# A change to a kernel

A Trainium2 kernel in Tile. Each change is traced through the code before it is run; then its result is given, and at the end why.

## The inputs

From the reference program:

~~~python
D_MODEL = 1024
BATCH = 1
SEQ = 2048
DEPTH = 2
GRID_W = 64
CTX_LEN = 256
N_GROUPS = 4
BRANCH_W = D_MODEL // N_GROUPS
D_MIX = N_GROUPS * BRANCH_W
HEAD_DIM = 64
EPS = 1e-6
ROPE_BASE = 10000.0
GLA_HEADS = BRANCH_W // HEAD_DIM
GLA_DV = HEAD_DIM
GLA_DK = HEAD_DIM // 2
GLA_RANK = 16
GLA_TAU = 16.0
GLA_CHUNK = 64
FNET_GROUPS = 4
FNET_GW = BRANCH_W // FNET_GROUPS
SWA_HEADS = BRANCH_W // HEAD_DIM
SWA_KV_HEADS = 2
SWA_GROUP = SWA_HEADS // SWA_KV_HEADS
SWA_WINDOW = 128
SWA_BLOCK = 128
NA_HEADS = BRANCH_W // HEAD_DIM
NA_KH_MAX = 8
NA_KW = 16
PROJ_WIDTH = (4 * GLA_HEADS * GLA_DK + 2 * GLA_RANK + 2 * BRANCH_W
              + 2 * BRANCH_W
              + 2 * BRANCH_W + 2 * SWA_KV_HEADS * HEAD_DIM
              + 4 * BRANCH_W)
kernel_name = "hybrid_parallel_group_flow_trunk"
_drawn_inputs = setup_inputs
def setup_inputs(seed: int = 0) -> dict:
    key = jax.random.key(seed)
    ks = jax.random.split(key, 20)
    def nrm(k, shape, s):
        return jax.random.normal(k, shape, jnp.float32) * s
    return {
        "x": nrm(ks[0], (BATCH, SEQ, D_MODEL), 1.0),
        "c": nrm(ks[1], (BATCH, D_MODEL), 1.0),
        "ctx": nrm(ks[2], (BATCH, CTX_LEN, D_MODEL), 1.0),
        "c_ctx": nrm(ks[3], (D_MODEL,), 1.0),
        "norm_w": 1.0 + nrm(ks[4], (DEPTH, D_MODEL), 0.02),
        "ada_w": nrm(ks[5], (DEPTH, D_MODEL, 3 * D_MODEL), 0.5 * D_MODEL ** -0.5),
        "ada_b": nrm(ks[6], (DEPTH, 3 * D_MODEL), 0.02),
        "w_in": nrm(ks[7], (DEPTH, D_MODEL, PROJ_WIDTH), D_MODEL ** -0.5),
        "w_out": nrm(ks[8], (DEPTH, D_MIX, D_MODEL), D_MIX ** -0.5),
        "gla_dec_w": nrm(ks[9], (DEPTH, 2, GLA_RANK, GLA_HEADS * GLA_DK), GLA_RANK ** -0.5),
        "gla_dec_b": nrm(ks[10], (DEPTH, 2, GLA_HEADS * GLA_DK), 0.5),
        "gla_out_norm": 1.0 + nrm(ks[11], (DEPTH, GLA_DV), 0.02),
        "fnet_w": nrm(ks[12], (DEPTH, BRANCH_W, BRANCH_W), BRANCH_W ** -0.5),
        "swa_q_norm": 1.0 + nrm(ks[13], (DEPTH, HEAD_DIM), 0.02),
        "swa_k_norm": 1.0 + nrm(ks[14], (DEPTH, HEAD_DIM), 0.02),
        "swa_sink": nrm(ks[15], (DEPTH, SWA_HEADS), 0.5),
        "na_q_norm": 1.0 + nrm(ks[16], (DEPTH, HEAD_DIM), 0.02),
        "na_k_norm": 1.0 + nrm(ks[17], (DEPTH, HEAD_DIM), 0.02),
        "na_rel_bias": nrm(ks[18], (DEPTH, NA_HEADS, 2 * NA_KH_MAX - 1, 2 * NA_KW - 1), 0.1),
    }
def setup_inputs(seed=0):
    import zlib
    import numpy as np
    out = dict(_drawn_inputs(seed))
    spreads = {}
    factors = {'ctx': 3.676,
     'norm_w': 8.0,
     'ada_b': 3.374,
     'gla_out_norm': 8.0,
     'swa_q_norm': 8.0,
     'swa_k_norm': 8.0,
     'swa_sink': 8.0,
     'na_q_norm': 8.0,
     'na_k_norm': 8.0,
     'na_rel_bias': 8.0}
    for name, (base, spread) in spreads.items():
        noise = np.random.default_rng([zlib.crc32(name.encode()), seed]).standard_normal(out[name].shape)
        drawn = base * np.exp(spread * noise) if base else spread * noise
        out[name] = __import__('jax').numpy.asarray(drawn.astype(out[name].dtype))
    for name, factor in factors.items():
        out[name] = (out[name] * factor).astype(out[name].dtype)
    return out
~~~

## The kernel

This version passes the check below. Parts that the changes do not touch are left out, as marked.

~~~python
from contextlib import ExitStack
import numpy as np
import concourse.bass as bass
import concourse.tile as tile
from concourse import mybir
F32 = mybir.dt.float32
F32R = mybir.dt.float32r
U8 = mybir.dt.uint8
I32 = mybir.dt.int32
AF = mybir.ActivationFunctionType
ALU = mybir.AluOpType
PSUM = bass.MemoryType.PSUM
AX = mybir.AxisListType
D = 1024
KB = 8
SUB = 256
NSUB = 9
# ... lines 18 to 21 left out
HPB = 3
# ... lines 23 to 29 left out
CG_COL = (0, 8, 24, 32)
CG_TYPE = (0, 1, 1, 2)
class Kern:
# ... lines 33 to 36 left out
        if self.dbg is not None and any(name.startswith(d) for d in self.dbg):
# ... lines 38 to 40 left out
    def build(self, upto=99):
        nc, tc, a = self.nc, self.tc, self.a
        with ExitStack() as ctx:
            self.const = ctx.enter_context(tc.tile_pool(name="const", bufs=1))
            self.hp = ctx.enter_context(tc.tile_pool(name="hp", bufs=HPB))
            self.wp = ctx.enter_context(tc.tile_pool(name="wp", bufs=2))
            self.xp = ctx.enter_context(tc.tile_pool(name="xp", bufs=2))
            self.ev = ctx.enter_context(tc.tile_pool(name="ev", bufs=2))
            self.sm = ctx.enter_context(tc.tile_pool(name="sm", bufs=4))
            self.pp = ctx.enter_context(tc.tile_pool(name="pp", bufs=2, space=PSUM))
            self.pS = ctx.enter_context(tc.tile_pool(name="pS", bufs=1, space=PSUM))
            self.pm = ctx.enter_context(tc.tile_pool(name="pm", bufs=2, space=PSUM))
            self.py = ctx.enter_context(tc.tile_pool(name="py", bufs=1, space=PSUM))
            self.ph = ctx.enter_context(tc.tile_pool(name="ph", bufs=1, space=PSUM))
            self.consts()
            self.trunk()
    def cload(self, name, shape, src, dt=F32):
# ... lines 58 to 60 left out
    def consts(self):
        nc, a = self.nc, self.a
        nc.scalar.preload_act_table_set("exp_and_others")
        self.idn = self.cload("idn", [128, 128], a["idn"])
        self.ucum = self.cload("ucum", [128, 2, 128], a["ucum"])
        self.lmask = self.const.tile([128, 8, 128], U8, name="lmask")
        lm = self.xp.tile([128, 8, 128], F32, tag="xa", name="lm")
# ... lines 68 to 76 left out
    def layer_consts(self, L):
        nc, a = self.nc, self.a
        def bc(name, n, bufs=1):
            t = self.const.tile([128, n], F32, name=f"{name}_{L}", tag=name, bufs=bufs)
            nc.sync.dma_start(t, a[name][L].rearrange("(o d) -> o d", o=1).to_broadcast([128, n]))
            return t
        self.wcq, self.wck = bc("wcq", 256), bc("wck", 128)
        self.wdq, self.wdk = bc("wdq", 256), bc("wdk", 256)
        for w in (self.wcq, self.wdq):
            nc.vector.tensor_scalar(out=w, in0=w, scalar1=0.125, scalar2=None, op0=ALU.mult)
        self.won = bc("won", 256)
        ns = self.nsink[L] = bc("sink", 4, 2)
# ... lines 89 to 95 stand in the diff
        csb = pool.tile([128, 2, D], F32, name="csb", tag="csb", bufs=1)
        for i, nm in enumerate(("c", "c_ctx")):
            nc.sync.dma_start(csb[:, i], a[nm].rearrange("(o d) -> o d", o=1).to_broadcast([128, D]))
        nc.scalar.activation(out=csb, in_=csb, func=AF.Silu)
        for part in parts:
            lo, n = (0, 16) if part == 0 else (16, 8)
            acc = self.const.tile([128, n, 2], F32, name=f"ada{L}", tag=f"ada{part}", bufs=2)
            ab = self.const.tile([128, n], F32, name=f"adab{L}", tag=f"adab{part}", bufs=2)
            nc.sync.dma_start(ab, a["ada_b"][L][:, lo:lo + n])
            for b in range(n):
                for c in range(2):
# ... lines 107 to 109 left out
                    for s in range(2):
                        j = pool.tile([128, 512], F32, tag="adaj", name="adaj", bufs=1)
                        nc.vector.tensor_tensor_reduce(out=j, in0=w, in1=csb[:, s, cc], scale=1.0,
                                                       scalar=acc[:, b, s:s + 1] if c else 0.0,
                                                       op0=ALU.mult, op1=ALU.add, accum_out=acc[:, b, s:s + 1])
            nc.vector.tensor_tensor(out=acc, in0=acc, in1=ab.rearrange("p (b o) -> p b o", o=1).to_broadcast([128, n, 2]), op=ALU.add)
            if part == 0:
                nw = self.const.tile([128, 8], F32, name=f"nw{L}", tag="nw", bufs=2)
                nc.sync.dma_start(nw, a["norm_w"][L])
                am = self.const.tile([128, 8, 2], F32, name=f"am{L}", tag="am", bufs=2)
                nc.vector.scalar_tensor_tensor(out=am, in0=acc[:, 8:16], scalar=1.0,
                                               in1=nw.rearrange("p (b o) -> p b o", o=1).to_broadcast([128, 8, 2]),
# ... lines 122 to 127 stand in the diff
        ms = self.sm.tile([128, n], F32, tag=f"ms{n}{tag}", name="ms")
        nc.vector.tensor_scalar(out=ms, in0=ss, scalar1=scale, scalar2=EPS, op0=ALU.mult, op1=ALU.add)
# ... lines 130 to 145 stand in the diff
        return hi, lo
    def mm3(self, out, ah, al, bh, bl):
        nc = self.nc
        for k in range(KB):
# ... lines 150 to 156 stand in the diff
        st = 1 if s == 0 else 0
        for t in range(2):
            c = slice(t * 128, t * 128 + 128)
            x = self.xp.tile([128, KB, 128], F32, tag="xa", name="x")
            nc.sync.dma_start(x, self.xsrc[L][s][:, :, c])
            sq = self.xp.tile([128, KB, 128], F32, tag="xb", name="sq", bufs=1)
            nc.scalar.activation(out=sq, in_=x, func=AF.Square)
            nc.gpsimd.tensor_tensor(out=sq[:, 0:4], in0=sq[:, 0:4], in1=sq[:, 4:8], op=ALU.add)
            p1 = self.ph.tile([128, 512], F32, tag="h", name="p1")
            for k in range(4):
                nc.tensor.matmul(p1[:, 0:1], sq[:, k], self.ocol, start=(k == 0), stop=(k == 3))
            rs = self.rstd(p1[:, 0:1], 1, 1.0)
            rb = self.sm.tile([128, 128], F32, tag="rb", name="rb", bufs=2)
            nc.vector.tensor_copy(out=rb, in_=rs.to_broadcast([128, 128]))
            nc.tensor.matmul(p1[:, 128:256], rb, self.idn, start=True, stop=True)
            nc.vector.tensor_tensor(out=x, in0=x, in1=p1[:, 128:256].rearrange("p (o c) -> p o c", o=1).to_broadcast([128, KB, 128]), op=ALU.mult)
            for k in range(KB):
                nc.vector.tensor_scalar(out=x[:, k], in0=x[:, k], scalar1=self.mod[L, "am"][:, k, st:st + 1],
# ... lines 175 to 180 stand in the diff
        hh, hl = h
        wh, wl = w
        if name in ("aqk", "ag", "bg", "cg", "dg"):
            ps = self.pp.tile([128, 2, SUB], F32, tag="p", name="ps")
            for b in range(2):
                c = slice(b * 128, b * 128 + 128)
                self.mm3(ps[:, b], lambda k: wh[:, k, c], lambda k: wl[:, k, c], lambda k: hh[:, k], lambda k: hl[:, k])
            e = self.ev.tile([128, 2, SUB], F32, tag="e", name="ev")
            if name == "aqk":
                nc.scalar.activation(out=e[:, 1], in_=ps[:, 0], func=AF.Copy, scale=32.0 ** -0.5)
# ... lines 191 to 205 stand in the diff
            c = slice(t * 128, t * 128 + 128)
            self.mm3(ps[:, t], lambda k: hh[:, k, c], lambda k: hl[:, k, c], lambda k: wh[:, k], lambda k: wl[:, k])
        e = self.ev.tile([128, 2, SUB], F32, tag="e", name="ev")
        if name in ("av", "bv"):
            nc.scalar.copy(e, ps)
            nc.sync.dma_start((self.sav if name == "av" else self.sbv)[s], e)
        elif name == "dv":
            nc.scalar.copy(e, ps)
# ... lines 214 to 223 left out
    def split_t(self, e, n, dst, s, grid=False):
# ... lines 225 to 229 left out
        hi = self.ev.tile([128, 2, 256], F32R, tag="sq", name="th")
        lo = self.ev.tile([128, 2, 256], F32R, tag="e", name="tl")
# ... lines 232 to 278 left out
    def gla_fast(self, L, s, head, pool):
        nc = self.nc
        full = not (s == 0 and L == 1)
        kq, av, sa = head
# ... lines 283 to 294 left out
        A = pool.tile([128, 2, SUB], F32, tag="A", name="A", bufs=2)
        B = pool.tile([128, 2, SUB], F32, tag="B", name="B", bufs=2)
# ... lines 297 to 302 left out
        for t in range(2):
            T = 2 * s + t
            c = slice(t * 128, t * 128 + 128)
            rec = pool.tile([128, 2, 256], F32, tag="rec", name="rec", bufs=3)
            pk = self.pm.tile([128, 512], F32, tag="m", name="pk")
            for d in range(2):
                nc.tensor.transpose(pk[:, d * 128:d * 128 + 128], A[:, d, c], self.idn)
            ktt = pool.tile([128, 2, 128], F32, tag="ktt", name="ktt", bufs=2)
            nc.scalar.copy(ktt, pk[:, 0:256].rearrange("p (d c) -> p d c", d=2))
            pu = self.pm.tile([128, 2, 256], F32, tag="m", name="pu")
            for d in range(2):
                nc.tensor.matmul(pu[:, d], ktt[:, d], av[:, t], start=True, stop=True)
            uf = pool.tile([128, 256], F32, tag="uf", name="uf", bufs=2)
            for d, o in ((0, uf), (1, rec[:, 1])):
# ... lines 317 to 329 stand in the diff
                    sfe = pool.tile([128, 256], F32, tag="sfe", name="sfe", bufs=2)
                    nc.vector.tensor_scalar(out=sfe, in0=self.sf, scalar1=ee[:, t, 0:1], scalar2=None, op0=ALU.mult)
                    nc.tensor.matmul(po[:, 0:256], B[:, 0, c], sfe, start=True, stop=True)
                for h in range(4):
                    hc = slice(h * 64, h * 64 + 64)
                    nc.tensor.matmul(po[:, hc], P[:, h], av[:, t, hc], start=(self.sf is None), stop=True, skip_group_check=True)
                nc.scalar.copy(rec[:, 0], po[:, 0:256])
            sf = self.const.tile([128, 256], F32, tag="sf", name="sf", bufs=2)
# ... lines 338 to 347 left out
            nc.sync.dma_start(self.so[T][:, 640:642], ee[:, 2 + t])
    def gla_heads(self, subs, pool, bufs=2):
        nc = self.nc
        sa = pool.tile([128, len(subs), 2, 256], F32, tag="sa", name="sa", bufs=1)
        sr = pool.tile([128, len(subs), 2, 256], F32, tag="sr", name="sr", bufs=1)
        out = []
        for i, s in enumerate(subs):
            kq = pool.tile([128, 2, SUB], F32, tag="kq", name="kq", bufs=bufs)
# ... lines 356 to 364 stand in the diff
            nc.scalar.activation(out=sa[:, i], in_=pz, func=AF.Abs)
            nc.vector.tensor_scalar(out=sr[:, i], in0=pz, scalar1=-1.0, scalar2=0.0, op0=ALU.mult, op1=ALU.max)
            out.append((kq, av, sa[:, i]))
        nc.scalar.activation(out=sa, in_=sa, func=AF.Exp, scale=-1.0)
        nc.scalar.activation(out=sa, in_=sa, func=AF.Ln, bias=1.0)
        nc.gpsimd.tensor_tensor(out=sa, in0=sa, in1=sr, op=ALU.add)
        return out
    def gla_slow(self, L, s, pool):
        nc = self.nc
        full = not (s == 0 and L == 1)
        kq, av, sa = self.gla_heads([s], pool, 1)[0]
# ... lines 376 to 401 left out
        for t in range(2):
            c = slice(t * 128, t * 128 + 128)
            rec = pool.tile([128, 2, 256], F32, tag="rec", name="rec", bufs=2)
# ... lines 405 to 418 left out
        for t in range(2):
            T = 2 * s + t
            rec, uf = recs[t]
            if full:
                P = self.gla_scores(ab, kq, t, pool)
# ... lines 424 to 443 left out
    def gla_levels(self, kq, cum, pool):
        nc = self.nc
        ab = pool.tile([128, 8, 2, SUB], F32, tag="ab", name="ab", bufs=1)
        for i, b in enumerate(LEVELS):
            cf = cum[:, 0].rearrange("p (n f b) -> p n f b", f=2, b=b)
            cb = cum[:, 1].rearrange("p (n f b) -> p n f b", f=2, b=b)
# ... lines 450 to 453 left out
            xa = x[:, 0].rearrange("p (n f b) -> p n f b", f=2, b=b)
# ... lines 455 to 468 left out
    def gla_scores(self, ab, kq, t, pool):
        nc = self.nc
        c = slice(t * 128, t * 128 + 128)
        P = pool.tile([128, 4, 128], F32, tag="P", name="P", bufs=1)
        for g in range(2):
            for h in range(4):
                r = slice(32 * h, 32 * h + 32)
                ps = self.pm.tile([128, 4, 128], F32, tag="m", name="psl")
# ... lines 477 to 490 left out
    def gla_guard(self, L):
# ... lines 492 to 502 left out
        with tc.If(ok < 1):
            with tc.tile_pool(name=f"gs{L}", bufs=1) as pool:
                self.sf = None
                for s in range(NSUB):
                    self.gla_slow(L, s, pool)
    def gla_bwd(self, L, pool):
        nc = self.nc
# ... lines 510 to 516 stand in the diff
                nc.sync.dma_start(rec[:, 256:512], self.so[T][:, 256:512])
                nc.sync.dma_start(rec[:, 640:642], self.so[T][:, 640:642])
            if full:
# ... lines 520 to 526 stand in the diff
                sq = pool.tile([128, 256], F32, tag="bsq", name="bsq", bufs=2)
                nc.scalar.activation(out=sq, in_=o, func=AF.Square)
                ss = self.sm.tile([128, 4], F32, tag="gss", name="gss")
                nc.vector.tensor_reduce(out=ss, in_=sq.rearrange("p (h d) -> p h d", d=64), op=ALU.add, axis=AX.X)
                rs = self.rstd(ss, 4, 1.0 / 64, "g")
                nc.gpsimd.tensor_tensor(out=o, in0=o, in1=self.won, op=ALU.mult)
                nc.vector.tensor_tensor(out=sq.rearrange("p (h d) -> p h d", d=64), in0=o.rearrange("p (h d) -> p h d", d=64),
                                        in1=rs.rearrange("p (h o) -> p h o", o=1).to_broadcast([128, 4, 64]), op=ALU.mult)
# ... lines 535 to 541 stand in the diff
            if sb is None:
                nc.vector.tensor_copy(out=s2, in_=rec[:, 256:512])
            else:
                nc.vector.scalar_tensor_tensor(out=s2, in0=sb, scalar=rec[:, 641:642], in1=rec[:, 256:512], op0=ALU.mult, op1=ALU.add)
            sb = s2
    def fnet(self, L, pool, ctx):
        nc, a = self.nc, self.a
        nk = 2 if ctx else 9
        wf = pool.tile([128, 2, 256], F32, tag="wf", name="wf", bufs=1)
        nc.sync.dma_start(wf, a["fnet_w"][L])
        cs64 = pool.tile([128, 2, 128], F32, tag="cs64", name="cs64", bufs=1)
# ... lines 553 to 559 stand in the diff
        XT = pool.tile([128, 2, 2, 9, 128], F32, tag="XT", name="XT", bufs=1)
        for cb in range(2):
            cc = slice(cb * 128, cb * 128 + 128)
            if ctx:
                v = pool.tile([128, 16, 128], F32, tag="v", name="v", bufs=1)
                nc.sync.dma_start(v[:, 0:2], self.sbv[0][:, :, cc])
                w = pool.tile([128, 16, 128], F32, tag="sd", name="sd", bufs=1)
                nc.vector.tensor_tensor(out=w[:, 0], in0=v[:, 0], in1=v[:, 1], op=ALU.add)
                nc.vector.tensor_tensor(out=w[:, 1], in0=v[:, 0], in1=v[:, 1], op=ALU.subtract)
# ... lines 569 to 599 stand in the diff
                if not ctx and lo < 8:
                    m0 = max(lo, 1)
                    nc.vector.tensor_tensor(out=yv[:, 16 - m0:16 - hi:-1, ::-1], in0=pa[0][:, m0 - lo:], in1=bs[:, m0 - lo:], op=ALU.subtract)
            if ctx:
                nc.sync.dma_start(self.y[L][1][0][:, ob], yT[:, 0:256])
            else:
                for s in range(1, 9):
                    nc.sync.dma_start(self.y[L][1][s][:, ob], yT[:, (s - 1) * 256:s * 256])
    def fft16(self, pool, cc):
# ... lines 609 to 613 left out
        sd = pool.tile([128, 16, 128], F32, tag="sd", name="sd", bufs=1)
# ... lines 615 to 671 left out
    def load_q(self, pool, src, n):
# ... lines 673 to 682 left out
        for q, st, ss in parts:
            for x in ss:
                for o in range(2):
                    self.nc.sync.dma_start(x[64 * o:64 * o + 64], src(d))
                d += 1
            self.nc.scalar.copy(q, st)
# ... lines 689 to 695 stand in the diff
    def attend(self, pool, qa, qb, h, kloc, nloc, kc, bias, nsink=None, split=False):
        nc = self.nc
        n, a0 = nloc + 256, 512 - nloc
        p = self.pS.tile([128, 1024], F32, tag="s", name="pse")
        for lo, hi, k in ((a0, 512, kloc), (512, 768, kc)):
            if hi > lo:
                nc.tensor.matmul(p[:, lo:hi], qa[:, h], k, start=True, stop=False)
                nc.tensor.matmul(p[:, lo:hi], qb[:, h], k, start=False, stop=True)
        S = pool.tile([128, 772], F32, tag="S", name="S", bufs=3)
        m = self.sm.tile([128, 4], F32, tag="am", name="am", bufs=6)
        so, pi = S[:, 0:n], p[:, a0:768]
        if split:
            so, pi = (x.rearrange("p (a b) -> p a b", a=2) for x in (so, pi))
        nc.vector.tensor_tensor_reduce(out=so, in0=pi, in1=bias, scale=-1.0, scalar=3e38 if nsink is None else nsink,
                                       op0=ALU.add, op1=ALU.min, accum_out=m[:, 0:1])
        w = n
        if nsink is not None:
            nc.gpsimd.tensor_copy(out=S[:, n:n + 1], in_=nsink)
# ... lines 714 to 728 stand in the diff
    def pipeline(self, items, lead=2, early=5):
        n = len(items)
        res = [None] * n
        for i in range(-early, n + lead):
            if i + early < n and items[i + early][0] is not None:
                items[i + early][0]()
            if 0 <= i < n:
                res[i] = items[i][1]()
            if i >= lead:
                items[i - lead][2](res[i - lead])
    def kv_tiles(self, pool, kt, vt, h0, t0, n):
# ... lines 740 to 742 left out
        if n:
            kst = pool.tile([128, 2, 1024], F32R, tag="kst", name="kst", bufs=2)
            self.load_k(pool, kst, kt, h0, t0, n)
        vc = pool.tile([128, 2, 2, 128], F32R, tag="vc", name="vc", bufs=1)
        for c in range(2):
            self.load_v(pool, vc[:, c], vt[c * 128:c * 128 + 128, h0 * 64:h0 * 64 + 128])
        return kc, vc, kst
    def head_out(self, pool, st, i, S, vs, out):
        nc = self.nc
        if i == 0:
# ... lines 753 to 759 stand in the diff
        nc.scalar.copy(half, py[64:128])
        nc.vector.tensor_tensor(out=half, in0=py[0:64], in1=half, op=ALU.add)
        hv = half.rearrange("p a (r c) -> p a r c", c=out.shape[-1])
        nc.gpsimd.tensor_tensor(out=out, in0=hv[:, 0], in1=hv[:, 1], op=ALU.add)
    def swa(self, L, pool, jobs):
# ... lines 765 to 767 left out
        lat = [j for j in jobs if j >= 0]
# ... lines 769 to 773 left out
        def front(j, h):
# ... lines 775 to 784 left out
            vs = [vc[:, c, g] for c in range(2)]
# ... lines 786 to 788 left out
            k0, k1 = (b0 - base) * 128, (b1 - base + 1) * 128
# ... lines 790 to 792 left out
            S = self.attend(pool, qa, qb, h, kst[:, g, k0:k1], k1 - k0, kc[:, g], bias, ns, j == 15)
# ... lines 794 to 803 left out
    def na(self, L, pool, rg):
# ... lines 805 to 812 left out
        def front(hp, cg, i):
            c0 = CG_COL[cg]
            kc, vc, kst = st[hp]
            if i == 0:
                st["q"] = self.load_q(pool, lambda d: grid[d].rearrange("(h d) a b c -> d h a b c", d=64)[:, 2 * hp:2 * hp + 2, rg, cg], 2)
                vs = []
                for n in range(ng):
                    vd = pool.tile([128, 2, 128], F32R, tag="vd", name="vd", bufs=10)
                    src = svd[256 + (r0 + 4 * n) * 64:256 + (r0 + 4 * n + 4) * 64].rearrange("(r c) d -> r c d", c=64)
# ... lines 822 to 830 left out
            kv = kst[:, i].rearrange("p (r c) -> p r c", c=64)[:, 0:r1 - r0, c0:c0 + 32]
            S = self.attend(pool, qa, qb, i, kv, nloc, kc[:, i], st["b", i][:, a0:768])
# ... lines 833 to 843 left out
    def na_ctx_rows(self, L, pool):
# ... lines 845 to 849 left out
        def front(hp, t, i):
            if i == 0:
                st["q"] = self.load_q(pool, lambda d: sqd[d].rearrange("(h d) t -> d h t", d=64)[:, 2 * hp:2 * hp + 2, t * 128:t * 128 + 128], 2)
            kc, vc, _ = st[hp]
# ... lines 854 to 863 left out
    def prep_mix(self, L, s):
        nc = self.nc
        hh = self.hp.tile([128, KB, SUB], F32R, tag="hh", name="mh")
        hl = self.hp.tile([128, KB, SUB], F32R, tag="hl", name="ml")
        for t in range(2):
            c = slice(t * 128, t * 128 + 128)
            g = self.xp.tile([128, KB, 128], F32, tag="xa", name="g")
            y = self.xp.tile([128, KB, 128], F32, tag="xb", name="y", bufs=1)
# ... lines 872 to 878 stand in the diff
        return hh, hl
    def out_proj(self, L, subs):
        nc, a = self.nc, self.a
        with self.tc.high_priority():
            mix = {s: self.prep_mix(L, s) for s in subs}
        for j in range(4):
            with self.tc.high_priority():
                wh, wl = self.load_w(a["w_out"][L, j])
            for s in subs:
                st = 1 if s == 0 else 0
                hh, hl = mix[s]
                ps = self.pp.tile([128, 2, SUB], F32, tag="p", name="pso")
                for b in range(2):
                    c = slice(b * 128, b * 128 + 128)
                    self.mm3(ps[:, b], lambda k: wh[:, k, c], lambda k: wl[:, k, c], lambda k: hh[:, k], lambda k: hl[:, k])
                x = self.ev.tile([128, 2, SUB], F32, tag="sq", name="xo")
                nc.sync.dma_start(x, self.xsrc[L][s][:, 2 * j:2 * j + 2])
                for b in range(2):
                    nc.vector.scalar_tensor_tensor(out=x[:, b], in0=ps[:, b], scalar=self.mod[L, "gm"][:, 2 * j + b, st:st + 1], in1=x[:, b], op0=ALU.mult, op1=ALU.add)
                nc.sync.dma_start(self.xdst[L][s][:, 2 * j:2 * j + 2], x)
    def scratch(self, L):
        a = self.a
        sc = lambda n, shp: [self.scr(f"{n}{L}_{i}", shp) for i in range(NSUB)]
        if L == 0:
            self.xsrc[L] = [a["xin"][s] for s in range(NSUB)]
            self.xdst[L] = sc("x", [128, KB, SUB])
# ... lines 905 to 912 stand in the diff
        self.svc, self.svd = self.scr(f"vc{L}", [NT * 128, 128]), self.scr(f"vd{L}", [NT * 128, 256])
        self.so = [self.scr(f"so{L}_{i}", [128, 644]) for i in range(NT)]
        self.sg[L] = [sc(f"g{m}", [128, 2, SUB]) for m in range(4)]
        self.y[L] = [sc(f"y{m}", [128, 2, SUB]) for m in range(4)]
        self.sf = None
# ... lines 918 to 937 stand in the diff
    def mix_a(self, L, subs, extra=None):
        with self.tc.tile_pool(name=f"ga{L}_{subs[0]}", bufs=2) as p:
            heads = self.gla_heads(subs, p, 3)
            for s, hd in zip(subs, heads):
                self.gla_fast(L, s, hd, p)
            if extra is not None:
                self.ada(*extra, p)
# ... lines 945 to 968 stand in the diff
            self.layer_consts(L)
            if L == 0:
                with tc.tile_pool(name="ada0", bufs=2) as p, tc.high_priority():
# ... lines 972 to 1001 stand in the diff
    A = {}
    xa = np.concatenate([np.asarray(i["ctx"])[0], np.asarray(i["x"])[0]], 0)
    A["xin"] = _ci(xa.reshape(NSUB, SUB, KB, 128).transpose(0, 3, 2, 1))
    A["c"] = _ci(np.asarray(i["c"])[0])
    A["c_ctx"] = _ci(np.asarray(i["c_ctx"]))
    A["norm_w"] = _ci(np.asarray(i["norm_w"]).reshape(2, KB, 128).transpose(0, 2, 1))
    A["ada_b"] = _ci(np.asarray(i["ada_b"]).reshape(2, 24, 128).transpose(0, 2, 1))
    A["ada_w"] = _ci(np.asarray(i["ada_w"]).transpose(0, 2, 1).reshape(2, 24, 128, D))
    w = np.asarray(i["w_in"])
    def blk(cols):
        return w[:, :, cols].reshape(2, KB, 128, -1).transpose(0, 2, 1, 3)
    A["w_lr"] = _ci(blk(np.arange(*LR)))
# ... lines 1014 to 1023 stand in the diff
    A["wck"] = _ci(np.tile(np.asarray(i["swa_k_norm"]), (1, 2)))
    A["wdq"] = _ci(np.tile(np.asarray(i["na_q_norm"]), (1, 4)))
    A["wdk"] = _ci(np.tile(np.asarray(i["na_k_norm"]), (1, 4)))
    A["sink"] = _ci(np.asarray(i["swa_sink"]))
    A["fnet_w"] = _ci(np.asarray(i["fnet_w"]).reshape(2, 2, 128, 256).transpose(0, 2, 1, 3))
    A["nbias"] = _nbias(np.asarray(i["na_rel_bias"]))
    A.update(_consts())
    return A
def _nbias(rb):
    out = np.full((2, 3, 3, 128, 4, 512), NEG, np.float32)
    for rt, rg in enumerate((0, 1, 3)):
        r0, r1 = RG_ROWS[rg]
        for ct, cg in enumerate((0, 1, 3)):
            c0 = CG_COL[cg]
# ... lines 1038 to 1044 left out
            dx = np.clip(kc - qc, -15, 15) + 15
            ok, dy, dx = np.broadcast_arrays(ok, dy, dx)
# ... lines 1047 to 1050 left out
def _consts():
    A = {}
# ... lines 1053 to 1078 left out
    k1 = np.arange(128)
    def dft(L, r, k2s):
        o = []
        for k2 in k2s:
# ... lines 1083 to 1108 left out
~~~

## The check

Each version is built for the chip and then run in the instruction-level simulator with its race detector on. The run must end, and the outputs must be finite and agree with the reference within bounds. A version can fail by a data race, a semaphore race, a deadlock, NaN or inf, wrong values, a read of memory that it has not written, or a refusal by the build. The simulator fills memory that was never written with NaN and refuses most reads of bytes that still belong to an earlier tile. Tile gives a tile its slot at its first write; tiles of one tag take their slots in the order in which the code first writes them, while other ready work may be reordered; a deadlock over slots is found when the kernel is built.

## Change 1, to the kernel above

~~~diff
--- before.py
+++ after.py
@@ -89,7 +89,7 @@
         nc.vector.tensor_scalar(out=ns, in0=ns, scalar1=-1.0, scalar2=None, op0=ALU.mult)
         self.flag = self.const.tile([128, 4], F32, name=f"flag{L}", tag="flag")
         nc.vector.memset(self.flag, 0.0)
-        self.decx = self.const.tile([33, 256], F32, name=f"decx{L}", tag="decx")
+        self.decx = self.const.tile([65, 256], F32, name=f"decx{L}", tag="decx")
         nc.sync.dma_start(self.decx, a["decx"][L])
     def ada(self, L, parts, pool):
         nc, a = self.nc, self.a
@@ -122,6 +122,7 @@
                                                op0=ALU.add, op1=ALU.mult)
                 self.mod[L, "am"], self.mod[L, "bm"] = am, acc[:, 0:8]
             else:
+                nc.vector.tensor_scalar(out=acc, in0=acc, scalar1=0.5, scalar2=None, op0=ALU.mult)
                 self.mod[L, "gm"] = acc
     def rstd(self, ss, n, scale, tag=""):
         nc = self.nc
@@ -130,16 +131,21 @@
         rs = self.sm.tile([128, n], F32, tag=f"rs{n}{tag}", name="rs")
         nc.gpsimd.tensor_tensor(out=rs, in0=ms, in1=self.mhalf.to_broadcast([128, n]), op=ALU.pow)
         return rs
-    def load_w(self, src, n=256, tag=""):
-        nc = self.nc
-        lo = self.wp.tile([128, KB, n], F32R, tag="wlo" + tag, name="wlo", bufs=1 if tag else 2)
-        hi = self.wp.tile([128, KB, n], F32R, tag="whi" + tag, name="whi", bufs=1 if tag else 2)
-        kb = KB if tag else 2
-        for i in range(0, KB, kb):
-            k = slice(i, i + kb)
+    def load_w_lr(self, src):
+        nc = self.nc
+        w = self.wp.tile([128, KB, 64], F32R, tag="wlr", name="wlr", bufs=1)
+        raw = self.wp.tile([128, 2, 256], F32, tag="wraw", name="wraw", bufs=3).rearrange("p a (b n) -> p (a b) n", n=32)[:, 0:KB]
+        nc.sync.dma_start(raw, src)
+        nc.scalar.copy(w[:, :, 0:32], raw)
+        nc.vector.tensor_tensor(out=w[:, :, 32:64], in0=raw, in1=w[:, :, 0:32], op=ALU.subtract)
+        return w, None
+    def load_w(self, src):
+        nc = self.nc
+        lo = self.wp.tile([128, KB, 256], F32R, tag="wlo", name="wlo", bufs=2)
+        hi = self.wp.tile([128, KB, 256], F32R, tag="whi", name="whi", bufs=2)
+        for i in range(0, KB, 2):
+            k = slice(i, i + 2)
             raw = self.wp.tile([128, 2, 256], F32, tag="wraw", name="wraw", bufs=3)
-            if tag:
-                raw = raw.rearrange("p a (b n) -> p (a b) n", n=n)[:, 0:KB]
             nc.sync.dma_start(raw, src[:, k])
             nc.scalar.copy(hi[:, k], raw)
             (nc.gpsimd if i % 4 else nc.vector).tensor_tensor(out=lo[:, k], in0=raw, in1=hi[:, k], op=ALU.subtract)
@@ -150,7 +156,7 @@
             nc.tensor.matmul(out, ah(k), bh(k), start=(k == 0), stop=False)
             nc.tensor.matmul(out, ah(k), bl(k), start=False, stop=False)
             nc.tensor.matmul(out, al(k), bh(k), start=False, stop=(k == KB - 1))
-    def prep_h(self, L, s):
+    def prep_h(self, L, s, save):
         nc = self.nc
         hh = self.hp.tile([128, KB, SUB], F32R, tag="hh", name="hh")
         hl = self.hp.tile([128, KB, SUB], F32R, tag="hl", name="hl")
@@ -175,6 +181,19 @@
                                         scalar2=self.mod[L, "bm"][:, k, st:st + 1], op0=ALU.mult, op1=ALU.add)
             nc.scalar.copy(hh[:, :, c], x)
             nc.gpsimd.tensor_tensor(out=hl[:, :, c], in0=x, in1=hh[:, :, c], op=ALU.subtract)
+            if save:
+                nc.sync.dma_start(self.sh[s][:, :, c], x)
+        return hh, hl
+    def reload_h(self, s):
+        nc = self.nc
+        hh = self.hp.tile([128, KB, SUB], F32R, tag="hh", name="hh2")
+        hl = self.hp.tile([128, KB, SUB], F32R, tag="hl", name="hl2")
+        for t in range(2):
+            c = slice(t * 128, t * 128 + 128)
+            x = self.xp.tile([128, KB, 128], F32, tag="xa", name="x2")
+            nc.sync.dma_start(x, self.sh[s][:, :, c])
+            nc.scalar.copy(hh[:, :, c], x)
+            nc.gpsimd.tensor_tensor(out=hl[:, :, c], in0=x, in1=hh[:, :, c], op=ALU.subtract)
         return hh, hl
     def project(self, L, name, s, h, w):
         nc = self.nc
@@ -191,15 +210,18 @@
                 nc.scalar.copy(e[:, 0], ps[:, 1])
                 nc.sync.dma_start(self.skq[s], e)
             else:
-                nc.scalar.copy(e, ps)
+                nc.scalar.activation(out=e, in_=ps, func=AF.Tanh, scale=0.5)
+                nc.vector.scalar_tensor_tensor(out=e, in0=e, scalar=1.0, in1=ps, op0=ALU.add, op1=ALU.mult)
                 nc.sync.dma_start(self.sg[L]["abcd".index(name[0])][s], e)
             return
         if name == "lr":
             ps = self.pp.tile([128, 512], F32, tag="p", name="plr")
-            self.mm3(ps[0:32, 0:SUB], lambda k: wh[:, k], lambda k: wl[:, k], lambda k: hh[:, k], lambda k: hl[:, k])
+            for k in range(KB):
+                nc.tensor.matmul(ps[0:64, 0:SUB], wh[:, k], hh[:, k], start=(k == 0), stop=False)
+                nc.tensor.matmul(ps[0:64, 0:SUB], wh[:, k], hl[:, k], start=False, stop=(k == KB - 1))
             e = self.ev.tile([128, 2, SUB], F32, tag="e", name="ev")
-            nc.scalar.copy(e[0:32, 0], ps[0:32, 0:SUB])
-            nc.sync.dma_start(self.slr[s], e[0:32, 0])
+            nc.scalar.copy(e[0:64, 0], ps[0:64, 0:SUB])
+            nc.sync.dma_start(self.slr[s], e[0:64, 0])
             return
         ps = self.pp.tile([128, 2, SUB], F32, tag="p", name="ps")
         for t in range(2):
@@ -317,13 +339,17 @@
                 nc.vector.scalar_tensor_tensor(out=o, in0=pu[:, d], scalar=ee[:, 2 * d + t, 0:1], in1=self.bmask, op0=ALU.mult, op1=ALU.mult)
             if full:
                 P = pool.tile([128, 4, 128], F32, tag="P", name="P", bufs=2)
-                for h in range(4):
-                    r = slice(32 * h, 32 * h + 32)
-                    ps = self.pm.tile([128, 2, 128], F32, tag="m", name="psl", padded_shape=[128, 4, 128])
-                    for d in range(2):
-                        nc.tensor.matmul(ps[:, d], A[r, d, c], B[r, d, c], start=True, stop=True, tile_position=(32 * h, 0))
-                    nc.scalar.copy(P[:, h], ps[:, 0])
-                    nc.vector.copy_predicated(P[:, h], self.lmask[:, 7], ps[:, 1])
+                for h0, n in ((0, 2), (2, 1), (3, 1)):
+                    if n == 2:
+                        ps = self.pS.tile([128, 2, 4, 128], F32, tag="s", name="psl")
+                    else:
+                        ps = self.pm.tile([128, 1, 4, 128], F32, tag="m", name="psl")
+                    for h in range(h0, h0 + n):
+                        r = slice(32 * h, 32 * h + 32)
+                        for d in range(2):
+                            nc.tensor.matmul(ps[:, h - h0, d], A[r, d, c], B[r, d, c], start=True, stop=True, tile_position=(32 * h, 0))
+                    nc.scalar.copy(P[:, h0:h0 + n], ps[:, :, 0])
+                    nc.vector.copy_predicated(P[:, h0:h0 + n], self.lmask[:, 7:8].to_broadcast([128, n, 128]), ps[:, :, 1])
                 nc.gpsimd.tensor_tensor(out=P, in0=P, in1=self.dmul.rearrange("p (o c) -> p o c", o=1).to_broadcast([128, 4, 128]), op=ALU.mult)
                 po = self.py.tile([128, 512], F32, tag="y", name="po")
                 if self.sf is not None:
@@ -356,9 +382,9 @@
             nc.sync.dma_start(kq, self.skq[s])
             av = pool.tile([128, 2, 256], F32, tag="av", name="av", bufs=bufs)
             nc.sync.dma_start(av, self.sav[s])
-            lrt = pool.tile([33, 2, 128], F32, tag="lrt", name="lrt", bufs=bufs)
-            nc.vector.memset(lrt[32:33], 1.0)
-            nc.sync.dma_start(lrt[0:32].rearrange("p t c -> p (t c)"), self.slr[s])
+            lrt = pool.tile([65, 2, 128], F32, tag="lrt", name="lrt", bufs=bufs)
+            nc.vector.memset(lrt[64:65], 1.0)
+            nc.sync.dma_start(lrt[0:64].rearrange("p t c -> p (t c)"), self.slr[s])
             pz = self.pm.tile([128, 2, 256], F32, tag="m", name="pz")
             for t in range(2):
                 nc.tensor.matmul(pz[:, t], lrt[:, t], self.decx, start=True, stop=True)
@@ -510,7 +536,7 @@
         sb = None
         for T in [1, 0] + list(range(17, 1, -1)):
             full = not (T < 2 and L == 1)
-            rec = pool.tile([128, 644], F32, tag="brec", name="brec", bufs=4)
+            rec = pool.tile([128, 644], F32, tag="brec", name="brec", bufs=3)
             if full:
                 nc.sync.dma_start(rec[:, 0:642], self.so[T][:, 0:642])
             else:
@@ -520,7 +546,7 @@
                 o = rec[:, 0:256]
                 if sb is not None:
                     po = self.py.tile([128, 512], F32, tag="y", name="pob")
-                    sbe = pool.tile([128, 256], F32, tag="sbe", name="sbe", bufs=2)
+                    sbe = pool.tile([128, 256], F32, tag="sbe", name="sbe", bufs=1)
                     nc.vector.tensor_scalar(out=sbe, in0=sb, scalar1=rec[:, 640:641], scalar2=None, op0=ALU.mult)
                     nc.tensor.matmul(po[:, 0:256], rec[:, 512:640], sbe, start=True, stop=True)
                     nc.vector.tensor_tensor(out=o, in0=po[:, 0:256], in1=o, op=ALU.add)
@@ -535,7 +561,7 @@
                 pt = self.pm.tile([128, 512], F32, tag="m", name="pyt")
                 for b in range(2):
                     nc.tensor.transpose(pt[:, b * 128:b * 128 + 128], sq[:, b * 128:b * 128 + 128], self.idn)
-                y = pool.tile([128, 2, 128], F32, tag="by", name="by", bufs=2)
+                y = pool.tile([128, 2, 128], F32, tag="by", name="by", bufs=1)
                 nc.scalar.copy(y, pt[:, 0:256].rearrange("p (b c) -> p b c", b=2))
                 nc.sync.dma_start(self.y[L][0][T // 2][:, :, (T % 2) * 128:(T % 2) * 128 + 128], y)
             s2 = self.const.tile([128, 256], F32, tag="sbk", name="sbk", bufs=2)
@@ -553,7 +579,7 @@
         nc.sync.dma_start(cs64, a["cs64"])
         G = pool.tile([128, 2, 2, 256], F32, tag="G", name="G", bufs=1)
         for cb in range(2):
-            pg = self.pm.tile([128, 2, 256], F32, tag="m", name="pg")
+            pg = self.pS.tile([128, 4, 256], F32, tag="s", name="pg")[:, 0:2]
             for i in range(2):
                 nc.tensor.matmul(pg[:, i], cs64[:, i], wf[:, cb], start=True, stop=True)
             nc.scalar.copy(G[:, cb], pg)
@@ -569,31 +595,34 @@
                 yr, yn = {0: w[:, 0], 1: w[:, 1]}, {}
             else:
                 yr, yn = self.fft16(pool, cc)
-            for k2 in range(nk):
-                T = pool.tile([128, 384], F32, tag="T", name="T", bufs=3)
-                if ctx:
-                    nc.sync.dma_start(T[:, 0:256], a["tdftc"][k2])
-                else:
-                    nc.sync.dma_start(T, a["tdft"][k2])
-                px = self.pm.tile([128, 2, 128], F32, tag="m", name="px")
-                nc.tensor.matmul(px, yr[k2], T[:, 0:256], start=True, stop=(k2 not in yn))
-                if k2 in yn:
-                    nc.tensor.matmul(px, yn[k2], T[:, 128:384], start=False, stop=True)
-                nc.scalar.copy(XT[:, cb, :, k2], px)
+            for k0 in range(0, nk, 4):
+                k1 = min(k0 + 4, nk)
+                px = self.pS.tile([128, 4, 2, 128], F32, tag="s", name="px")
+                for k2 in range(k0, k1):
+                    T = pool.tile([128, 384], F32, tag="T", name="T", bufs=2)
+                    if ctx:
+                        nc.sync.dma_start(T[:, 0:256], a["tdftc"][k2])
+                    else:
+                        nc.sync.dma_start(T, a["tdft"][k2])
+                    nc.tensor.matmul(px[:, k2 - k0], yr[k2], T[:, 0:256], start=True, stop=(k2 not in yn))
+                    if k2 in yn:
+                        nc.tensor.matmul(px[:, k2 - k0], yn[k2], T[:, 128:384], start=False, stop=True)
+                for i in range(2):
+                    (nc.scalar.copy if i else nc.vector.tensor_copy)(out=XT[:, cb, i, k0:k1], in_=px[:, 0:k1 - k0, i])
         groups = [(0, 2)] if ctx else [(0, 4), (4, 8), (8, 9)]
         kk = 2 if ctx else 16
         for ob in range(2):
             oc = slice(ob * 128, ob * 128 + 128)
-            yT = pool.tile([128, 2048], F32, tag="yT", name="yT", bufs=1)
+            yT = pool.tile([128, 2048], F32, tag=("v", "sd")[ob], name="yT", bufs=1)
             yv = yT[:, 0:kk * 128].rearrange("p (a b) -> p b a", b=kk)
             for lo, hi in groups:
                 n = (hi - lo) * 128
                 pa = []
+                p = self.pS.tile([128, 2, 512], F32, tag="s", name="pab")
                 for i in range(2):
-                    p = self.pm.tile([128, 512], F32, tag="m", name="pab")
                     for cb in range(2):
-                        nc.tensor.matmul(p[:, 0:n], G[:, cb, i, oc], XT[:, cb, i, lo:hi].rearrange("p a b -> p (a b)"), start=(cb == 0), stop=(cb == 1))
-                    pa.append(p[:, 0:n].rearrange("p (a b) -> p a b", b=128))
+                        nc.tensor.matmul(p[:, i, 0:n], G[:, cb, i, oc], XT[:, cb, i, lo:hi].rearrange("p a b -> p (a b)"), start=(cb == 0), stop=(cb == 1))
+                    pa.append(p[:, i, 0:n].rearrange("p (a b) -> p a b", b=128))
                 bs = pool.tile([128, 4, 128], F32, tag="bs", name="bs", bufs=2)[:, 0:hi - lo]
                 nc.scalar.copy(bs, pa[1])
                 nc.vector.tensor_tensor(out=yv[:, lo:hi], in0=pa[0], in1=bs, op=ALU.add)
@@ -689,7 +718,7 @@
         return qa, qb
     def load_v(self, pool, dst, src):
         nc = self.nc
-        v = pool.tile([128, 2, 64], F32, tag="vr", name="vr", bufs=4)
+        v = pool.tile([128, 2, 64], F32, tag="vr", name="vr", bufs=3)
         nc.sync.dma_start(v.rearrange("p h d -> p (h d)"), src)
         nc.scalar.copy(dst[:, :, 0:64], v)
         nc.gpsimd.tensor_tensor(out=dst[:, :, 64:128], in0=v, in1=dst[:, :, 0:64], op=ALU.subtract)
@@ -714,15 +743,16 @@
             w = n + 1
         nc.scalar.activation(out=S[:, 0:w], in_=S[:, 0:w], func=AF.Exp, scale=-1.0, bias=m[:, 0:1], accum_out=m[:, 1:2])
         nc.vector.reciprocal(out=m[:, 2:3], in_=m[:, 1:2])
-        nc.vector.tensor_scalar(out=S[:, 0:n], in0=S[:, 0:n], scalar1=m[:, 2:3], scalar2=None, op0=ALU.mult)
-        return S
-    def pt_split(self, S, n, hi, lo):
+        dg = pool.tile([128, 128], F32, tag="dg", name="dg", bufs=2)
+        nc.gpsimd.tensor_tensor(out=dg, in0=self.idn, in1=m[:, 2:3].to_broadcast([128, 128]), op=ALU.mult)
+        return S, dg
+    def pt_split(self, S, dg, n, hi, lo):
         nc = self.nc
         c0 = 0
         for w in ((4, 2) if n == 6 else (3, 2) if n == 5 else (n,)):
             p = self.pm.tile([128, 4, 128], F32, tag="m", name="ppt")
             for i in range(w):
-                nc.tensor.transpose(p[:, i], S[:, (c0 + i) * 128:(c0 + i + 1) * 128], self.idn)
+                nc.tensor.matmul(p[:, i], S[:, (c0 + i) * 128:(c0 + i + 1) * 128], dg, start=True, stop=True)
             nc.scalar.copy(hi(c0, c0 + w), p[:, 0:w])
             nc.vector.tensor_tensor(out=lo(c0, c0 + w), in0=p[:, 0:w], in1=hi(c0, c0 + w), op=ALU.subtract)
             c0 += w
@@ -753,7 +783,7 @@
             st["py"] = self.py.tile([128, 2, 2, 128], F32, tag="y", name="py")
         py = st["py"][:, i]
         pt = pool.tile([128, 6, 2, 128], F32R, tag="pt", name="pt", bufs=2)
-        self.pt_split(S, len(vs), lambda a, b: pt[:, a:b, 0], lambda a, b: pt[:, a:b, 1])
+        self.pt_split(*S, len(vs), lambda a, b: pt[:, a:b, 0], lambda a, b: pt[:, a:b, 1])
         for c, v in enumerate(vs):
             nc.tensor.matmul(py, v, pt[:, c], start=(c == 0), stop=(c == len(vs) - 1))
         half = pool.tile([64, 2, 128], F32, tag="half", name="half", bufs=1)
@@ -872,7 +902,6 @@
             for m in range(4):
                 nc.sync.dma_start(g[:, 2 * m:2 * m + 2], self.sg[L][m][s][:, :, c])
                 nc.sync.dma_start(y[:, 2 * m:2 * m + 2], self.y[L][m][s][:, :, c])
-            nc.scalar.activation(out=g, in_=g, func=AF.Silu)
             nc.vector.tensor_tensor(out=y, in0=y, in1=g, op=ALU.mult)
             nc.scalar.copy(hh[:, :, c], y)
             nc.gpsimd.tensor_tensor(out=hl[:, :, c], in0=y, in1=hh[:, :, c], op=ALU.subtract)
@@ -905,8 +934,9 @@
         else:
             self.xsrc[L] = self.xdst[0]
             self.xdst[L] = [None] + [a["out"][s] for s in range(NSUB - 1)]
+        self.sh = sc("h", [128, KB, SUB])
         self.skq, self.sbv, self.sav = (sc(n, [128, 2, SUB]) for n in ("kq", "bv", "av"))
-        self.slr = sc("lr", [32, SUB])
+        self.slr = sc("lr", [64, SUB])
         self.sqc, self.skd = (self.scr(f"{n}{L}", [2, 256, NT * 128]) for n in ("qc", "kd"))
         self.skc, self.sqd = self.scr(f"kc{L}", [2, 128, NT * 128]), self.scr(f"qd{L}", [2, 256, SUB])
         self.sqd_grid = self.scr(f"qg{L}", [2, 256, 4, 4, 128])
@@ -918,20 +948,20 @@
     def chunk_w(self, L, nm):
         with self.tc.high_priority():
             if nm == "lr":
-                return self.load_w(self.a["w_lr"][L], 32, "lr")
+                return self.load_w_lr(self.a["w_lr"][L])
             return self.load_w(self.a["w_in"][L, CHUNKS.index(nm)])
-    def chunks(self, L, subs, names, h):
+    def chunks(self, L, subs, names, h, ws={}):
         for nm in names:
-            w = self.chunk_w(L, nm)
+            w = ws.get(nm) or self.chunk_w(L, nm)
             for s in subs:
                 if not (L == 1 and s == 0 and nm in ("cq", "dq", "bv", "ag", "bg", "cg", "dg")):
                     self.project(L, nm, s, h[s], w)
-    def first_chunks(self, L, subs, names):
+    def first_chunks(self, L, subs, names, save=True):
         h = {}
         w = {nm: self.chunk_w(L, nm) for nm in names}
         for s in subs:
             with self.tc.high_priority():
-                h[s] = self.prep_h(L, s)
+                h[s] = self.prep_h(L, s, save and not (L == 1 and s == 0))
             for nm in names:
                 self.project(L, nm, s, h[s], w[nm])
         return h
@@ -945,24 +975,24 @@
     def mix_b(self, L, ctx):
         with self.tc.tile_pool(name=f"fn{L}_{int(ctx)}", bufs=2) as p:
             self.fnet(L, p, ctx)
-    def attention(self, L, name, *phases):
-        with self.tc.tile_pool(name=f"at{L}_{name}", bufs=2) as p:
+    def attention(self, L, *phases):
+        with self.tc.tile_pool(name=f"at{L}", bufs=2) as p:
             items = []
             for ph in phases:
                 if ph is None:
                     items += self.na_ctx_rows(L, p)
                 elif isinstance(ph, int):
                     items += self.na(L, p, ph)
-                elif callable(ph):
-                    items.append((None, lambda: None, lambda r, ph=ph: ph()))
-                else:
+                elif isinstance(ph, tuple):
+                    run, nop = lambda *r, f=ph[1]: f(), lambda *r: None
+                    items.append((None, run, nop) if ph[0] == "before" else (None, nop, run))
+                elif ph:
                     items += self.swa(L, p, ph)
             self.pipeline(items)
     def trunk(self):
         tc = self.tc
         T1, T2, T3 = [0, 1, 2], [3, 4, 5], [6, 7, 8]
-        first, gates = ["lr", "av", "aqk"], ["ag", "bg", "cg", "dg"]
-        rest = ["ckv", "cq", "dk", "dv", "dq", "bv"]
+        first, kv, gates = ["lr", "av", "aqk"], ["bv", "ckv", "dk", "dv"], ["ag", "bg", "cg", "dg"]
         for L in range(2):
             lat = lambda subs: [s for s in subs if not (L == 1 and s == 0)]
             self.scratch(L)
@@ -972,30 +1002,36 @@
                     self.ada(0, [0], p)
             h = self.first_chunks(L, T1, first)
             self.mix_a(L, T1, (0, [1]) if L == 0 else (1, [1]))
-            self.chunks(L, T1, rest + gates, h)
+            self.chunks(L, T1, kv, h)
             if L == 0:
                 self.mix_b(L, True)
             else:
                 self.out_proj(0, T2)
-                self.out_proj(0, T3)
             h = self.first_chunks(L, T2, first)
             self.mix_a(L, T2, (1, [0]) if L == 0 else None)
-            self.chunks(L, T2, rest + gates, h)
-            h = self.first_chunks(L, T3, ["bv"])
-            self.chunks(L, T3, first, h)
+            self.chunks(L, T2, kv + ["dq"], h)
+            h = self.first_chunks(L, T3, first, False)
             self.mix_a(L, T3)
-            self.mix_b(L, False)
-            self.chunks(L, T3, ["ckv", "cq", "dk", "dv", "dq"], h)
+            self.chunks(L, T3, kv, h)
+            ws = {nm: self.chunk_w(L, nm) for nm in ("cq", "dq")}
             self.gla_guard(L)
             with tc.tile_pool(name=f"gb{L}", bufs=2) as p:
                 self.gla_bwd(L, p)
-            self.chunks(L, T3, gates, h)
+                self.fnet(L, p, False)
+            self.chunks(L, T3, ["cq", "dq"] + gates, h, ws)
+            def again(subs, names):
+                with tc.high_priority():
+                    h = {s: self.reload_h(s) for s in subs}
+                self.chunks(L, subs, names, h)
+            out = lambda subs: ("after", lambda: self.out_proj(L, subs))
+            redo = lambda subs, names: ("before", lambda: again(subs, names))
             ctx = ([-2, -1], None) if L == 0 else ([], )
-            self.attention(L, 0, ctx[0] + [0, 1, 2, 3], *ctx[1:], 0, lambda: self.out_proj(L, lat(T1)),
-                           [4, 5, 6, 7, 8, 9], 1, 2, lambda: self.out_proj(L, T2) if L == 1 else None,
-                           [10, 11, 12, 13, 14, 15], 3)
-            if L == 1:
-                self.out_proj(L, T3)
+            ph = [3, 2, [10, 11, 12, 13, 14, 15], redo(lat(T1), ["cq", "dq"] + gates), 0, ctx[0] + [0, 1, 2, 3], *ctx[1:]]
+            if L == 0:
+                ph += [out(T3), redo(T2, ["cq"] + gates), 1, [4, 5, 6, 7, 8, 9], out(T1)]
+            else:
+                ph += [redo(T2, ["cq"] + gates), out(T3), 1, [4, 5], [6, 7], out(lat(T1)), [8, 9], out([3, 4]), out([5])]
+            self.attention(L, *ph)
 def _ci(a):
     return np.ascontiguousarray(a)
 def _arrays(i):
@@ -1014,10 +1050,11 @@
     A["w_in"] = _ci(np.stack([blk(np.arange(*COLS[n])) for n in CHUNKS], 1))
     A["w_out"] = _ci(np.asarray(i["w_out"]).reshape(2, KB, 128, 4, 256).transpose(0, 3, 2, 1, 4))
     dw, db = np.asarray(i["gla_dec_w"]), np.asarray(i["gla_dec_b"])
-    dx = np.zeros((2, 33, 256), np.float32)
+    dx = np.zeros((2, 65, 256), np.float32)
     for d in range(2):
-        dx[:, 16 * d:16 * d + 16, 128 * d:128 * d + 128] = dw[:, d]
-        dx[:, 32, 128 * d:128 * d + 128] = db[:, d]
+        for o in (16 * d, 32 + 16 * d):
+            dx[:, o:o + 16, 128 * d:128 * d + 128] = dw[:, d]
+        dx[:, 64, 128 * d:128 * d + 128] = db[:, d]
     A["decx"] = dx
     A["won"] = _ci(np.tile(np.asarray(i["gla_out_norm"]), (1, 4)))
     A["wcq"] = _ci(np.tile(np.asarray(i["swa_q_norm"]), (1, 4)))
~~~

### Trace

1. Hunks in order.
- `decx` 33 to 65 rows; `gm` scaled by 0.5.
- `load_w_lr` new: `wlr` [128,8,64], hi in columns 0:32, lo in 32:64. `load_w` loses its tag path.
- `prep_h` saves `x` to `self.sh`; `reload_h` new, tags `hh`, `hl`, `xa`.
- `project`: gates use Tanh and a VectorE multiply with `ps`; `lr` writes 64 PSUM partitions.
- `gla_fast`: heads 0 and 1 share a two-bank `pS` tile.
- `gla_heads`: `lrt` 65 rows. `gla_bwd`: `brec` 3, `sbe` 1, `by` 1.
- `fnet`: `pg`, `px`, `pab` move to `pS`; `T` 2 bufs; `yT` takes tags `v`, `sd`.
- `vr` 3 bufs. `attend` returns `dg`; `pt_split` uses matmul against `dg`.
- `prep_mix` drops Silu. `scratch` adds `sh`; `slr` is 64 rows.
- `chunks`, `attention`, `trunk` reordered; host `dx` 65 rows.

2. Gate arithmetic. silu(x) = 0.5·x·(1+tanh(x/2)). The code stores `(e + 1.0) * ps` = 2·silu. `out_proj` is linear in the mix and multiplies by `gm`, now halved, and all four gates take this branch. The VectorE op has one PSUM input, `ps`. The product is restored.

3. `lr` path. `wh[:, k]` is [128,64], output `ps[0:64, 0:256]`, 16 matmuls, `start` only at k=0. Rows 0:32 hold hi·h, rows 32:64 lo·h. `dx` repeats `dw` at offsets 0, 16, 32, 48 and puts the bias in row 64, matched by `memset(lrt[64:65], 1.0)`. Partition 64 begins a quadrant. All 65 contraction rows are written before `pz`.

4. `gla_fast` scores. The Trainium skill, PSUM — Partial Sum Buffer, states that different row tiles must not write one bank together. `[128,2,4,128]` fp32 is 4096 B: head 0 at bytes 0 to 1023 (bank 0), head 1 at 2048 to 3071 (bank 1). Heads 2 and 3 take separate `pm` tiles. d=1's `start` clears bits only, and d=0 is complete. The `s` slot was already 4096 B (`pse` [128,1024]); banks stay 2+2+2+1+1 = 8. ScalarE and VectorE reads are chained through `P`.

5. `fnet` PSUM. nk=9: groups k0=0, 4, 8. `px[:, j]` covers 1024 B; j=0,1 in bank 0, j=2,3 in bank 1. Both matmuls of a k2 issue before the next `start=True`, and matmuls complete in program order, so no open group loses its bits. Copies read `px[:, 0:1, i]` for k0=8, which is written. The two copies touch the same banks from two engines, and Tile serialises same-bank pairs of two engines within one tile. `pab`: i=0 bank 0, i=1 bank 1.

6. `yT` aliasing. `v` and `sd` are [128,16,128], 8192 B, equal to [128,2048]. `yT` for ob=0 waits on the last `v`, whose readers precede `XT`; `yT`'s writers come after `XT`. Same for `sd`. No cycle. Other tags inside `fft16` are left out.

7. `dg`, 2 bufs, pipeline lead 2. Trip i: `front(i)` writes dg_i, then `back(i-2)` reads dg_{i-2}. dg_0 slot A, dg_1 slot B, dg_2 needs A, freed by `back(0)`, which comes later in the code. Does `back(0)` need anything from `front(2)`? It needs S_0 (3 bufs, S_0 to S_2 live), dg_0, `pm`, `pt`, `py`. The GpSimd write of dg_2 has no slot until `back(0)`'s `pt_split` matmuls finish, and those use TensorE, ScalarE and VectorE only. Tile gives the slot at first write and runs other ready work, so `back(0)` goes first. The final GpSimd add in `head_out` is not a reader of dg_0. Overlap shrinks, no cycle. The maths: out[k,q] = S[q,k]·dg[q,q], the normalised transpose; the sink column n is beyond the blocks read.

8. `ws` across the guard. `whi`/`wlo` have 2 bufs; `cq` and `dq` take both after `dv` of T3 retires. They are read in `chunks(T3, ["cq","dq"]+gates)` after `tc.If`. `ag` then waits for `cq`'s readers, which need only h of T3. `gla_slow` shows no use of `wp` or `hp` in the printed lines; its middle is left out. `ws.get(nm)` returns a non-empty tuple.

9. Coverage of projections. T1: first, kv, then redo cq, dq, gates. T2: first, kv, dq, then redo cq, gates. T3: all. `sh` is written for s=0..5 (L=1: 1..5); `redo(lat(T1))` at L=1 reads 1,2 and `redo(T2)` 3..5. `again` runs within its own layer's `attention`, so `self.sh` is the right list.

10. Readers in attention, in code order. `na(3)` and `na(2)` come first and need dq for their rows. Latent rows 48 to 63 are tokens 3072/… the grid is 64 wide, so 32 rows in all; 4 groups of 8 rows, 512 tokens each: rg3 = subs 7,8; rg2 = subs 5,6; rg1 = 3,4; rg0 = 1,2. T2's early `dq` covers sub 5. Keys and values are all projected earlier. SWA blocks 10 to 15 = tokens 1280 to 2047 = subs 6,7,8, cq written.

11. The early stage. `pipeline` calls `items[i+5][0]` five trips early, so the first items of `na(0)` run stage 0 before the "before" redo. Does stage 0 read q? `load_q` sits in `front`, stage 1, which follows the redo's stage 1. Stage 0 bodies are left out; `front` reads `st[hp]` (k, v), already written. For SWA, the place of `load_q` is not printed; the name `front(j, h)` and `[4..9]` placed after `na(1)`'s items leave room either way.

12. `out_proj` inputs, L=0. `out(T3)` needs y for 6,7,8: SWA 10 to 15, na rg2, rg3, gla, fnet, gates: all before; as stage 2 it follows every earlier back. `out(T1)` is last. `out_proj(0, T2)` runs in L=1 before `first_chunks(T2)`, using `sg[0]`, `y[0]`, `mod[0,"gm"]`; `ada1` has 2 bufs. L=1: `out([1,2])` needs SWA 0 to 3 and rg0; `out([3,4])` SWA 4 to 7 and rg1; `out([5])` SWA 8, 9 and rg2. All precede.

13. `hh` slots, 3. L=0: redo T1 (3 tiles), then `out(T3)` at stage 2 of item n and `redo(T2)` at stage 1 of item n+1. Trip n+1 runs the redo, trip n+2 the out. Redo's tiles are freed by its own chunks, which need no mix tile. Weight tiles follow the same code order. At L=1, `redo(T2)` precedes `out(T3)` plainly.

14. Space. Pool `gb` now holds `gla_bwd` and `fnet` together; `yT` aliasing saves 8192 B, and `brec`, `sbe`, `by`, `T` save 2576+1024+1024+1536 B. `dg` adds 1024 B, `vr` drops 512 B. `fft16`'s tiles are left out, so the total cannot be formed.

15. Weighing. No printed line gives a certain fault. The riskiest new access is the dg_2 write with `bufs=2` under lead 2, closed because `pt_split`'s matmuls of `back(0)` depend on nothing in `front(2)`. Open are the `gb` pool size and the unprinted stage-0 bodies. The forecast is a pass, with a build refusal or deadlock as the residual risk.

Verdict before the run: it passes the check (chance of passing: 62 in 100).

### Result

The version passed the check.

## Why change 1 passed

A near version failed with a data race:

~~~text
PsumBankConflict: PSUM bank conflict (core 0): PE WRITE(psl_1012) and the earlier PE WRITE(psl_1012) both use PSUM bank 2, partitions 0-31, and nothing orders them: the earlier instruction is PE instruction #489 and engine PE is only synchronized with PE instructions through #479. PSUM collision: two Tensor Engine matmuls from different row tiles (stationary operands at SBUF partitions 0 and 32, tiling mode 32x128) write the same PSUM bank quadrant (partitions 0-127 and 0-127) without ordering. The PE array runs different row tiles of one tiling mode concurrently; on trn2 this is NRT error 1004 (PSUM_COLLISION) at 4 or more fp32 columns per matmul and silently wrong sums at 1-2 columns.
[cut]
~~~

From that version to this one:

~~~diff
--- before.py
+++ after.py
@@ -340,11 +340,15 @@
             if full:
                 P = pool.tile([128, 4, 128], F32, tag="P", name="P", bufs=2)
-                ps = self.pS.tile([128, 2, 4, 128], F32, tag="s", name="psl")
-                for d in range(2):
-                    for h in range(4):
+                for h0, n in ((0, 2), (2, 1), (3, 1)):
+                    if n == 2:
+                        ps = self.pS.tile([128, 2, 4, 128], F32, tag="s", name="psl")
+                    else:
+                        ps = self.pm.tile([128, 1, 4, 128], F32, tag="m", name="psl")
+                    for h in range(h0, h0 + n):
                         r = slice(32 * h, 32 * h + 32)
-                        nc.tensor.matmul(ps[:, d, h], A[r, d, c], B[r, d, c], start=True, stop=True, tile_position=(32 * h, 0))
-                nc.scalar.copy(P, ps[:, 0])
-                nc.vector.copy_predicated(P, self.lmask[:, 7:8].to_broadcast([128, 4, 128]), ps[:, 1])
+                        for d in range(2):
+                            nc.tensor.matmul(ps[:, h - h0, d], A[r, d, c], B[r, d, c], start=True, stop=True, tile_position=(32 * h, 0))
+                    nc.scalar.copy(P[:, h0:h0 + n], ps[:, :, 0])
+                    nc.vector.copy_predicated(P[:, h0:h0 + n], self.lmask[:, 7:8].to_broadcast([128, n, 128]), ps[:, :, 1])
                 nc.gpsimd.tensor_tensor(out=P, in0=P, in1=self.dmul.rearrange("p (o c) -> p o c", o=1).to_broadcast([128, 4, 128]), op=ALU.mult)
                 po = self.py.tile([128, 512], F32, tag="y", name="po")
~~~

The tightest place is the score block of `gla_fast`, where each head is its own row tile (`tile_position=(32 * h, 0)`). The deciding rule is in the Trainium skill, PSUM — Partial Sum Buffer: different row tiles may not write one bank at the same time, and software must keep them apart. The message states the same rule.

The near version wrote `ps[:, d, h]` into `[128, 2, 4, 128]`. That gives one 2048 B bank per d, with the four heads at 512 B steps inside it. Heads 0 and 1 (stationary partitions 0 and 32) therefore both wrote bank 2 with nothing ordering them, which is the pair the message names. The original kernel was protected by one `pm` tile per head, with `padded_shape=[128, 4, 128]`, a full bank.

This version writes `ps[:, h - h0, d]`, so the head index steps 2048 B. Head 0 fills bytes 0 to 1023 of the tile, in its first bank, and head 1 fills bytes 2048 to 3071 of the tile, in its second bank. Heads 2 and 3 each take a separate `pm` tile. The two d matmuls that share a bank belong to one row tile.

The near version's fault would raise error 1004 on a chip. This version on a chip: not run.

The trace in hindsight. Step 4 decided it: it cited the row-tile rule and placed heads 0 and 1 in separate banks.

Step 10 began "rows 48 to 63", then corrected itself: 2048/64 = 32 rows. Step 14 says "`yT` aliasing saves 8192 B" and then lists `brec` 2576, `sbe` 1024, `by` 1024, `T` 1536; these recount correctly. 

Steps 6, 8, 11 and 14 rested on left-out lines (`fft16` tags, `gla_slow`, stage-0 bodies, the `gb` total). Step 10 assumed the unprinted row-group ranges. The pass settles, for the build and simulator, the `gb` space, the `dg` slots under lead 2, and the early-stage reads.

To carry over. When row-tiled matmuls of one tiling mode (different `tile_position` rows) are packed into one PSUM tile on the same partitions, with nothing ordering them, compute each output's byte offset and check that the row-tile index is the one that steps a whole 2048 B bank.
